# A change to a kernel

A Trainium2 kernel in raw Bass for eight cores. Each change is traced through the code before it is run; then its result is given, and at the end why.

## The reference

~~~python
import math
import jax, jax.numpy as jnp
from jax import lax
import numpy as np
D_MODEL = 1024
BATCH = 1
SEQ = 16384
DEPTH = 1
DEC_BATCH = 2
DEC_SEQ = 8192
PAST_LEN = 128
N_GROUPS = 3
WINDOWS = (128, 512, 2048)
DILATIONS = (1, 4, 16)
HEADS_PER_GROUP = 8
HEAD_DIM = 64
ATTN_WIDTH = HEADS_PER_GROUP * HEAD_DIM
QKV_WIDTH = N_GROUPS * ATTN_WIDTH
CONV_WIDTH = 512
CONV_K = 3
N_BRANCH = 2
IN_WIDTH = 3 * QKV_WIDTH + ATTN_WIDTH + 4 * CONV_WIDTH + N_BRANCH * D_MODEL
RMS_EPS = 1e-6
NEG_BIG = -1e30
kernel_name = "hybrid_dilated_attn_shortconv_encoder"
def _alibi_slopes():
    n = N_GROUPS * HEADS_PER_GROUP
    s = 2.0 ** (-8.0 * np.arange(1, n + 1) / n)
    return jnp.asarray(s.astype(np.float32).reshape(N_GROUPS, HEADS_PER_GROUP))
def _split_points():
    sizes = [QKV_WIDTH, QKV_WIDTH, QKV_WIDTH, ATTN_WIDTH,
             CONV_WIDTH, CONV_WIDTH, CONV_WIDTH, CONV_WIDTH, N_BRANCH * D_MODEL]
    return [int(v) for v in np.cumsum(sizes)[:-1]]
def _rmsnorm(x, g):
    xf = x.astype(jnp.float32)
    y = xf * lax.rsqrt(jnp.mean(xf * xf, axis=-1, keepdims=True) + RMS_EPS) * g.astype(jnp.float32)
    return y.astype(x.dtype)
def _dilated_band_attention(q, k, v, dil, radius, slopes):
    B, S, H, Dh = q.shape
    L = S // dil
    blk = radius
    nb = -(-L // blk)
    Lp = nb * blk
    def to_res(t):
        return t.reshape(B, L, dil, H, Dh).transpose(0, 2, 1, 3, 4)
    qr, kr, vr = to_res(q), to_res(k), to_res(v)
    qb = jnp.pad(qr, ((0, 0), (0, 0), (0, Lp - L), (0, 0), (0, 0))).reshape(B, dil, nb, blk, H, Dh)
    def key_windows(t):
        tp = jnp.pad(t, ((0, 0), (0, 0), (blk, blk + Lp - L), (0, 0), (0, 0)))
        tb = tp.reshape(B, dil, nb + 2, blk, H, Dh)
        return jnp.concatenate([tb[:, :, :-2], tb[:, :, 1:-1], tb[:, :, 2:]], axis=3)
    kw, vw = key_windows(kr), key_windows(vr)
    s = jnp.einsum('brnqhd,brnkhd->brhnqk', qb, kw,
                   preferred_element_type=jnp.float32) * (1.0 / math.sqrt(Dh))
    n_idx = jnp.arange(nb)[:, None, None]
    qpos = n_idx * blk + jnp.arange(blk)[None, :, None]
    kpos = (n_idx - 1) * blk + jnp.arange(3 * blk)[None, None, :]
    rel = jnp.abs(kpos - qpos)
    valid = (rel <= radius) & (kpos >= 0) & (kpos < L)
    dist = (rel * dil).astype(jnp.float32)
    bias = -slopes[:, None, None, None] * dist[None]
    s = jnp.where(valid, s + bias, NEG_BIG)
    m = jnp.max(s, axis=-1, keepdims=True)
    p = jnp.exp(s - m)
    den = jnp.sum(p, axis=-1)
    o = jnp.einsum('brhnqk,brnkhd->brnqhd', p, vw.astype(jnp.float32))
    o = o / jnp.transpose(den, (0, 1, 3, 4, 2))[..., None]
    lse = (m[..., 0] + jnp.log(den)).transpose(0, 1, 3, 4, 2)
    o = o.reshape(B, dil, Lp, H, Dh)[:, :, :L].transpose(0, 2, 1, 3, 4).reshape(B, S, H, Dh)
    lse = lse.reshape(B, dil, Lp, H)[:, :, :L].transpose(0, 2, 1, 3).reshape(B, S, H)
    return o, lse
def _layer(x, norm_g, w_in, b_gate, conv_w, w_attn_out, w_conv_out, w_o):
    B, S, _ = x.shape
    hn = _rmsnorm(x, norm_g)
    proj = jnp.einsum('bsd,de->bse', hn, w_in)
    q, k, v, z_a, hc, gb, gc, z_b, g = jnp.split(proj, _split_points(), axis=-1)
    shp = (B, S, N_GROUPS, HEADS_PER_GROUP, HEAD_DIM)
    q, k, v = q.reshape(shp), k.reshape(shp), v.reshape(shp)
    slopes = _alibi_slopes()
    outs, lses = [], []
    for gi in range(N_GROUPS):
        dil = DILATIONS[gi]
        radius = WINDOWS[gi] // (2 * dil)
        o, l = _dilated_band_attention(q[:, :, gi], k[:, :, gi], v[:, :, gi], dil, radius, slopes[gi])
        outs.append(o)
        lses.append(l)
    wts = jax.nn.softmax(jnp.stack(lses), axis=0)
    attn = jnp.einsum('gbsh,gbshd->bshd', wts, jnp.stack(outs))
    attn = attn.reshape(B, S, ATTN_WIDTH).astype(x.dtype)
    a = jnp.einsum('bsc,cd->bsd', jax.nn.silu(z_a) * attn, w_attn_out)
    u = gc * hc
    up = jnp.pad(u, ((0, 0), (1, 1), (0, 0)))
    conv = conv_w[0] * up[:, :-2] + conv_w[1] * up[:, 1:-1] + conv_w[2] * up[:, 2:]
    c = jnp.einsum('bsc,cd->bsd', jax.nn.silu(z_b) * (gb * conv), w_conv_out)
    gates = jax.nn.sigmoid(g + b_gate)
    g_a, g_c = jnp.split(gates, N_BRANCH, axis=-1)
    merged = g_a * a + g_c * c
    return x + jnp.einsum('bsd,de->bse', merged, w_o)
def setup_inputs(seed: int = 0) -> dict:
    key = jax.random.key(seed)
    ks = jax.random.split(key, 10)
    f32 = jnp.float32
    x_prompt = jax.random.normal(ks[0], (BATCH, SEQ, D_MODEL), f32)
    x_sample = jax.random.normal(ks[1], (DEC_BATCH, DEC_SEQ, D_MODEL), f32)
    norm_g = 1.0 + 0.02 * jax.random.normal(ks[2], (DEPTH, D_MODEL), f32)
    w_in = jax.random.normal(ks[3], (DEPTH, D_MODEL, IN_WIDTH), f32) * D_MODEL ** -0.5
    b_gate = 0.01 * jax.random.normal(ks[4], (DEPTH, N_BRANCH * D_MODEL), f32)
    conv_w = jax.random.normal(ks[5], (DEPTH, CONV_K, CONV_WIDTH), f32) * CONV_K ** -0.5
    w_attn_out = jax.random.normal(ks[6], (DEPTH, ATTN_WIDTH, D_MODEL), f32) * ATTN_WIDTH ** -0.5
    w_conv_out = jax.random.normal(ks[7], (DEPTH, CONV_WIDTH, D_MODEL), f32) * CONV_WIDTH ** -0.5
    w_o = jax.random.normal(ks[8], (DEPTH, D_MODEL, D_MODEL), f32) * D_MODEL ** -0.5
    final_g = 1.0 + 0.02 * jax.random.normal(ks[9], (D_MODEL,), f32)
    return {"x_prompt": x_prompt, "x_sample": x_sample, "norm_g": norm_g, "w_in": w_in,
            "b_gate": b_gate, "conv_w": conv_w, "w_attn_out": w_attn_out,
            "w_conv_out": w_conv_out, "w_o": w_o, "final_g": final_g}
def reference(x_prompt, x_sample, norm_g, w_in, b_gate, conv_w, w_attn_out, w_conv_out, w_o, final_g):
    hp, hs = x_prompt, x_sample
    for l in range(DEPTH):
        hp = _layer(hp, norm_g[l], w_in[l], b_gate[l], conv_w[l], w_attn_out[l], w_conv_out[l], w_o[l])
        hs = _layer(hs, norm_g[l], w_in[l], b_gate[l], conv_w[l], w_attn_out[l], w_conv_out[l], w_o[l])
    y_prompt = _rmsnorm(hp, final_g)
    y_sample = _rmsnorm(hs, final_g)
    return (y_prompt, y_sample)
~~~

## The kernel

This version passes the check below. Parts that the changes do not touch are left out, as marked.

~~~python
import contextlib
import numpy as np
import ml_dtypes
import concourse.bass as bass
import concourse.mybir as mybir
from concourse.bass_utils import run_bass_kernel_spmd
F32 = mybir.dt.float32
BF16 = mybir.dt.bfloat16
AF = mybir.ActivationFunctionType
ALU = mybir.AluOpType
NCORES = 8
D = 1024
INW = 9216
TOK_CORE = 4096
NOWN = 2048
XROWS = 6144
OWN0 = 1024
EPS = 1e-6
DIL = (1, 4, 16)
KTN = (17, 20, 32)
KOV = (1, 4, 16)
VB_T = 192
NT = XROWS // 128
WT = XROWS
X_BYTES = 84224
C_Q, C_K, C_V, C_ZA, C_HC, C_GB, C_GC, C_ZB, C_G = 0, 1536, 3072, 4608, 5120, 5632, 6144, 6656, 7168
CF_HB, CF_CW, CF_FL, CF_BG, CF_MH = 0, 16, 28, 32, 48
def _slopes():
    n = 24
    s = 2.0 ** (-8.0 * np.arange(1, n + 1) / n)
    return s.astype(np.float32).reshape(3, 8)
def _etab():
    sl = _slopes()
    out = np.zeros((24, 128, 256), np.float32)
    off = np.arange(128).astype(np.int64)
    for t, base in enumerate((-64, 64)):
        ad = np.abs((off[:, None] + base) - off[None, :])
        valid = ad <= 64
        for g in range(3):
            for h in range(8):
                e = np.exp((-sl[g, h] * DIL[g]) * ad.astype(np.float32)).astype(np.float32)
                out[g * 8 + h, :, t * 128:(t + 1) * 128] = np.where(valid, e, 0.0)
    return out.astype(ml_dtypes.bfloat16)
def _patterns():
    idx = np.arange(128)
    p = np.zeros((128, 2, 64), np.float32)
    p[:, 0, :] = (idx < 64)[:, None]
    p[:, 1, :] = (idx >= 64)[:, None]
    return p.astype(ml_dtypes.bfloat16).reshape(128, 128)
class View:
    def __init__(self, ap2d):
        self.t = ap2d.tensor
        self.off = ap2d.offset
        self.ps = ap2d.ap[0][0]
        self.base = ap2d
    def ap(self, col, dims, p0=0, npart=128):
        return bass.AP(self.t, self.off + p0 * self.ps + col, [[self.ps, npart]] + [list(d) for d in dims])
    def cols(self, c0, n, p0=0, npart=128):
        return self.ap(c0, [[1, n]], p0, npart)
class Signal:
    def __init__(self, name, step=1):
        self.name, self.step = name, step
        self.total, self.sent, self.at = 0, 0, {}
        self.h = None
    def plan(self, key):
        self.total += self.step
        self.at[key] = self.total
    def done(self, ins, key):
        self.sent += self.step
        assert self.at[key] == self.sent, (self.name, key)
        ins.then_inc(self.h, self.step)
class Lane:
    def __init__(self, eng, own=None):
        self.e, self.own = eng, own
        self.met, self.held, self.n = {}, None, 0
    def wait_ge(self, sig, value):
        if value <= self.met.get(sig.name, 0):
            return
        self.met[sig.name] = value
        if self.held is not None:
            self.e.wait_ge(*self.held)
        self.held = (sig.h, value)
    def do(self, ins):
        if self.held is not None:
            ins._wait_ge(*self.held)
            self.held = None
        return ins
    def start(self):
        if self.held is not None:
            self.e.wait_ge(*self.held)
            self.held = None
        return self.e
    def keep(self, ins):
        self.do(ins).then_inc(self.own.h, 1)
        self.n += 1
    def wait_kept(self):
        self.wait_ge(self.own, self.n)
TILES = [8, 9, 10, 11, 7] + list(range(12, 41)) + list(range(0, 7)) + list(range(41, 48))
UNITS = [(hp, h, g) for hp in range(4) for h in range(2) for g in (2, 1, 0)]
CONV = [(0, 0), (1, 0), (0, 1), (1, 1), (2, 0), (3, 0), (2, 1), (3, 1)]
CONV += [(ct, c) for c in range(2, 8) for ct in range(4)]
ROLES = ("hc", "gc", "zb", "gb")
WBLOCKS = []
# ... lines 104 to 112 left out
def block_of(u, what):
    hp, h, g = UNITS[u]
    return (hp * 2 + h) * 10 + (9 if what == "za" else 3 * (2 - g) + "qkv".index(what))
def stage_a():
    part = lambda k, whats, ts: [("part", k, what, t) for t in ts for what in whats]
    out = [("load", 0), ("gain",)] + [("load", i) for i in range(1, 9)] + [("consts",)]
    out += [("cw", 0, 0), ("stat", 0), ("cw", 0, 1), ("stat", 1), ("cw", 0, 2), ("norm", 0), ("tr", 0), ("ht", 0)]
    out += part(0, ["hc"], [0])
    out += [("stat", 2), ("cw", 0, 3), ("norm", 1), ("tr", 1), ("ht", 1)]
    out += part(0, ["gc"], [0]) + part(0, ["hc", "gc"], [1])
    out += [("stat", 3), ("cw", 1, 0), ("norm", 2), ("tr", 2), ("ht", 2)]
    out += part(0, ["zb"], [0, 1]) + part(0, ROLES[:3], [2])
# ... lines 125 to 142 left out
    stat, norm, moved = 9, 9, []
# ... lines 144 to 162 left out
def pieces(u):
    hp, h, g = UNITS[u]
    nload = KOV[g] if h else 0
    out = [("q", u, c) for c in range(4)]
    if g == 0:
        out += [("k", u, 128 * h + 512 * c, 512) for c in range(4)]
        if not h:
            out.append(("k", u, 2048, 128))
    else:
        out += [("k", u, 512 * c, 512) for c in range(nload // 4, KTN[g] // 4)]
    return out + [("v", u, t0, min(4, KTN[g] - t0)) for t0 in range(nload, KTN[g], 4)]
def start_unit(u):
    return [("ustart", u)], [] if UNITS[u][1] else [("save", u)]
LEAD = 4
def shares(u, n):
    first = 6 if u > 0 and UNITS[u - 1][2] == 0 else (n + 3) // 4
    rest = n - first
    return [first] + [rest * (b + 1) // 3 - rest * b // 3 for b in range(3)]
def stage_b():
    out = []
    taken, issued = [0], [4]
    def ahead(n):
        while issued[0] < min(taken[0] + n, len(WBLOCKS)):
            out.append(("w", issued[0]))
            issued[0] += 1
    def take(u):
        taken[0] += 4 if UNITS[u][2] == 0 else 3
# ... lines 190 to 194 left out
    for u, (hp, h, g) in enumerate(UNITS):
# ... lines 196 to 204 left out
        else:
# ... lines 206 to 208 left out
            work = pieces(u + 1)
        n = shares(u, len(work))
        for b in range(4):
            mine, work = work[:n[b]], work[n[b]:]
            if g == 0:
                mine.append(("za", u, b))
            fin = (u, b - 1) if g == 0 and b else (u - 1, 3) if g == 2 and u and not b else None
            out.append(("s", u, 2 * b))
            if fin and not b:
                out += [("den",) + fin, ("rec",) + fin + (0,), ("rec",) + fin + (1,)]
            out.append(("s", u, 2 * b + 1))
# ... lines 220 to 223 left out
            out += mine[:-1] + [("av", u, 2 * b)]
            if fin and b:
                out.append(("rec",) + fin + (1,))
            out += mine[-1:] + [("av", u, 2 * b + 1)]
            if b == 3:
                out += end
            if g == 0:
                out.append(("thz", u, b))
            if fin and b:
                out.append(("muls",) + fin)
    ahead(8)
    return out
def stage_c():
    last = len(UNITS) - 1
    out = [("den", last, 3), ("rec", last, 3, 0)]
    mm = [0]
    def tick(b0):
        i = mm[0]
        out.append(("out", i, b0))
        mm[0] += 1
        if i:
            out.append(("fin", i - 1))
        if i + 2 < 28:
            out.append(("x3", i + 2))
    for n in range(64):
# ... lines 249 to 254 left out
        if n + LEAD < 64:
            out += [("gate",) + divmod(n + LEAD, 8) + (j,) for j in range(2)]
        if c > 0 and dt % 2 == 1:
            tick(6)
        if dt == 7 and c + 2 < 8:
            out.append(("chunk", c + 2))
        if n == 47:
# ... lines 262 to 266 left out
STAGE_A, STAGE_B, STAGE_C = stage_a(), stage_b(), stage_c()
def x_slot(i):
    return i if i < 8 else 8 + i % 6
def halves(i):
    return [(i, 0), (i, 1)] if i == 31 else [i]
def half_cols(key):
    return (512 * key[1], 512) if isinstance(key, tuple) else (0, 1024)
class Signals:
    def __init__(self):
        self.made = []
        def S(name, step=1):
            self.made.append(Signal(name, step))
            return self.made[-1]
        self.tr = S("s_tr")
        self.cp = S("s_convproj")
        self.pj = S("s_proj")
        self.sc = S("s_scores")
        self.ov = S("s_values")
        self.gt = S("s_gateproj")
        self.br = S("s_branch")
        self.wo = S("s_outproj")
        self.sq = S("s_square")
        self.hta = S("s_hT_act")
        self.hc = S("s_hc")
        self.sz = S("s_silu")
        self.ea = S("s_edge_act")
        self.qk = S("s_qk")
        self.ex = S("s_exp")
        self.va = S("s_v_act")
        self.dn = S("s_den")
        self.th = S("s_tanh_za")
        self.tg = S("s_tanh_gate")
        self.sq2 = S("s_square_out")
        self.cst = S("s_consts")
        self.nm = S("s_norm")
        self.htd = S("s_hT_dve")
        self.u = S("s_u")
        self.gz = S("s_gz")
        self.ed = S("s_edge_dve")
        self.gcs = S("s_gcs")
        self.one = S("s_ones")
        self.vb = S("s_v")
        self.rec = S("s_reciprocal")
        self.mk = S("s_masked")
        self.oacc = S("s_acc_dve")
        self.thz = S("s_silu_za")
        self.gst = S("s_ga")
        self.sg = S("s_gated")
        self.mg = S("s_merged")
        self.xs = S("s_resid")
        self.yn = S("s_y")
        self.rstd = S("s_rstd")
        self.rstd2 = S("s_rstd_out")
        self.act_own, self.dve_own, self.pool_own = S("s_act_own"), S("s_dve_own"), S("s_pool_own")
        many = lambda name, n: [S("%s%d" % (name, i), 16) for i in range(n)]
        self.d_xa, self.d_w, self.d_cw = many("d_xa", 14), many("d_w", 8), many("d_cw", 8)
        self.d_c, self.d_c2, self.d_gb, self.d_fg = S("d_c", 16), S("d_c2", 16), S("d_gb", 16), S("d_fg", 16)
        self.d_gcs, self.d_e = many("d_gcs", 2), many("d_e", 2)
        self.d_kl, self.d_vl, self.d_ks, self.d_vs = many("d_kl", 2), many("d_vl", 2), many("d_ks", 3), many("d_vs", 3)
        self.d_gst = many("d_gst", 2)
        self.d_la, self.d_lc = many("d_la", 2), many("d_lc", 2)
        self.d_wao, self.d_wco, self.d_gx, self.d_wo = S("d_wao", 16), S("d_wco", 16), many("d_gx", 8), many("d_wo", 8)
        self.d_x3, self.d_x3l, self.d_y = many("d_x3", 4), many("d_x3l", 4), many("d_y", 5)
        self.count()
    def count(self):
        self.hT = {}
        self.conv_use, self.piece_use, self.merge_use = [], [], []
        self.step_of = {}
        self.last_piece = {}
        early = [st for st in STAGE_B if st[0] == "gate"]
        for st in STAGE_A + STAGE_B + STAGE_C:
            kind, a = st[0], st[1:]
            if kind == "load":
                self.d_xa[x_slot(a[0])].plan(a[0])
            elif kind == "gain":
# ... lines 342 to 347 left out
            elif kind == "cw":
                n = 4 * a[0] + a[1]
                (self.d_w[n] if n < 8 else self.d_cw[n - 8]).plan(("cw", n))
            elif kind == "stat":
                self.sq.plan(a[0])
                self.rstd.plan(a[0])
# ... lines 354 to 357 left out
            elif kind == "ht":
                sig = self.htd if a[0] < 9 and a[0] % 2 else self.hta
                sig.plan(a[0])
                self.hT[TILES[a[0]]] = (sig, sig.at[a[0]])
            elif kind == "conv1":
                k = a[0]
# ... lines 364 to 424 left out
            elif kind == "muls":
                self.gst.plan(a)
                self.d_gst[(len(self.gst.at) - 1) % 2].plan(a)
            elif kind == "cw1":
                self.d_wao.plan(0)
# ... lines 430 to 437 left out
            elif kind == "chunk":
                self.d_la[a[0] % 2].plan(a[0])
                self.d_lc[a[0] % 2].plan(a[0])
            elif kind == "gate":
                self.gt.plan(a)
                self.tg.plan(a)
                (self.piece_use if st in early else self.merge_use).append(st)
            elif kind == "br":
                self.br.plan(a)
                self.sg.plan(a)
                self.merge_use.append(st)
            elif kind == "merge":
                self.mg.plan(a)
            elif kind == "x3":
                self.x3_signal(a[0]).plan(a[0])
            elif kind == "out":
                self.wo.plan((a[0], 0))
                self.wo.plan((a[0], 1))
                for key in halves(a[0]):
                    self.xs.plan(key)
                    self.sq2.plan(key)
                self.rstd2.plan(a[0])
            elif kind == "fin":
                for key in halves(a[0]):
                    self.yn.plan(key)
                    self.d_y[4 if key == (31, 1) else a[0] % 4].plan(key)
        self.fin_no = {key: n for n, key in enumerate(self.gst.at)}
        self.av_no = {key: n for n, key in enumerate(self.ov.at)}
        self.av_keys = list(self.ov.at)
        self.s_no = {key: n for n, key in enumerate(self.sc.at)}
        self.s_keys = list(self.sc.at)
        self.piece_no = {key: n for n, key in enumerate(self.piece_use)}
        self.conv_no = {key: n for n, key in enumerate(self.conv_use)}
        self.merge_no = {key: n for n, key in enumerate(self.merge_use)}
        self.fin_keys = list(self.gst.at)
    def x3_signal(self, i):
        return self.d_x3l[i - 28] if i >= 28 else self.d_x3[i % 4]
    def conv_read(self, use):
        k, what = use
        sig = {"hc": self.hc, "gc": self.u, "zb": self.sz, "gb": self.gz, "edge": self.ed}[what]
        return sig, sig.at[k]
    def piece_signal(self, use):
        if use[0] == "v":
            return self.va if UNITS[use[1]][2] == 2 else self.vb
        return self.qk
    def piece_read(self, use):
        if use[0] == "za":
            return self.thz, self.thz.at[use[1:]]
        if use[0] == "gate":
            return self.tg, self.tg.at[use[1:]]
        sig = self.piece_signal(use)
        return sig, sig.at[use]
    def merge_read(self, use):
        sig = self.tg if use[0] == "gate" else self.sg
        return sig, sig.at[use[1:]]
def build_program():
    nc = bass.Bass("TRN2", target_bir_lowering=False)
    xw = nc.dram_tensor("xw", [XROWS, D], F32, kind="ExternalInput")
    w_in = nc.dram_tensor("w_in", [INW, D], F32, kind="ExternalInput")
    w_ao = nc.dram_tensor("w_ao", [512, D], F32, kind="ExternalInput")
    w_co = nc.dram_tensor("w_co", [512, D], F32, kind="ExternalInput")
    w_o = nc.dram_tensor("w_o", [D, D], F32, kind="ExternalInput")
    gvec = nc.dram_tensor("gvec", [D], F32, kind="ExternalInput")
    fgvec = nc.dram_tensor("fgvec", [D], F32, kind="ExternalInput")
    cfp_d = nc.dram_tensor("cfp", [128, 32], F32, kind="ExternalInput")
    cbf_d = nc.dram_tensor("cbf", [128, 256], BF16, kind="ExternalInput")
    et_d = nc.dram_tensor("etab", [24 * 128, 256], BF16, kind="ExternalInput")
    y_d = nc.dram_tensor("y", [TOK_CORE, D], F32, kind="ExternalOutput")
    ga_d = nc.dram_tensor("ga_s", [4 * 128, TOK_CORE], BF16)
    gc_d = nc.dram_tensor("gc_s", [4 * 128, TOK_CORE], BF16)
    k_d = [nc.dram_tensor("k_s%d" % g, [128, KOV[g] * 128], BF16) for g in range(3)]
    v_d = [nc.dram_tensor("v_s%d" % g, [128, KOV[g] * VB_T], BF16) for g in range(3)]
    S = Signals()
    with contextlib.ExitStack() as es:
        def sb(name, shape, dt):
            return es.enter_context(nc.sbuf_tensor(name, shape, dt))
# ... lines 514 to 516 left out
        X_t = sb("X", [128, X_BYTES // 2], BF16)
        cf_t = sb("cf", [128, 64], F32)
        stat_t = sb("stat", [128, 32], F32)
        cbf_t = sb("cbfs", [128, 256], BF16)
        patt_t = sb("patt", [128, 128], BF16)
        ps_t = es.enter_context(nc.psum_tensor("ps", [128, 4096], F32))
        for s in S.made:
            s.h = es.enter_context(nc.semaphore(s.name))
        hnT, wbf, etv, cf, stat = View(hnT_t[:]), View(wbf_t[:]), View(et_t[:]), View(cf_t[:]), View(stat_t[:])
        patc, patt, ident = View(cbf_t[:, 0:128]), View(patt_t[:]), View(cbf_t[:, 128:256])
        def xb(boff, nbytes, dt):
            a = X_t[:, boff // 2:(boff + nbytes) // 2]
            return View(a.bitcast(F32) if dt == F32 else a)
        def bank(b, nb=1):
            return View(ps_t[:, 512 * b:512 * (b + nb)])
        def bank_bf(b):
            return View(ps_t[:, 512 * b:512 * (b + 1)].bitcast(BF16))
# ... lines 534 to 536 left out
        U_ = [xb(40960 + 2064 * i, 2064, F32) for i in range(4)]
        GZ_ = [xb(49216 + 2056 * i, 2056, F32) for i in range(4)]
# ... lines 539 to 555 left out
        GA_ = [xb(16384, 4096, BF16), xb(40960, 4096, BF16)]
        GC_ = [xb(20480, 4096, BF16), xb(45056, 4096, BF16)]
# ... lines 558 to 563 left out
        def mrg(m, dt):
            return xb(24576 + (8 * m + dt) * 1024, 1024, BF16).base
        def tg(c, dt, j):
            return tg_[(2 * (8 * c + dt) + j) % 8]
        def conv_cols(k):
            ct, c = CONV[k]
            a0 = 1 if c == 0 else 0
            return ct, c, a0, (513 - a0 if c == 7 else 512 - a0)
        def tiles_of(g, quad, bi):
            if g == 0:
                return 4 * quad + bi, 4 * quad + bi + 1
            if g == 1:
                return 4 * bi + quad, 4 * (bi + 1) + quad
            return 4 * quad + bi, 16 + 4 * quad + bi
        def k_start(g, h):
            return OWN0 + NOWN * h - 64 * DIL[g]
        def spread(g, dst, c, per):
            if g == 0:
                return dst.ap(512 * c, [[1, 512]]), [[1, 512]]
            if g == 1:
                return dst.ap(128 * c, [[512, 4], [1, 128]]) if per else dst.ap(512 * c, [[128, 4], [1, 128]]), [[1, 4], [4, 128]]
            return dst.ap(2048 * (c // 4) + 32 * (c % 4), [[128, 16], [1, 32]]), [[1, 16], [16, 32]]
        def unit_ready(u):
            p = pieces(u)
            return [x for x in p if x[0] != "v"][-1], [x for x in p if x[0] == "v"][-1]
        SA_LAST = {b: S.conv_read([u for n, u in enumerate(S.conv_use) if (n + 1) % 6 == b][-1]) for b in range(6)}
        SA_LAST[6], SA_LAST[7] = S.hT[TILES[46]], S.hT[TILES[47]]
        PB_RING = (0, 1, 7)
        PB_LAST = {b: S.piece_read([u for n, u in enumerate(S.piece_use) if PB_RING[n % 3] == b][-1]) for b in PB_RING}
        LAST_U = len(UNITS) - 1
        def sync_program(e):
            sp = Lane(e)
            for st in STAGE_A + STAGE_B + STAGE_C:
# ... lines 597 to 694 left out
                elif kind == "fin":
                    i = a[0]
                    if i == 30:
                        for s in S.made:
                            if s.step == 16 and s.total and s not in S.d_y:
                                sp.wait_ge(s, s.total)
                    for key in halves(i):
                        c0, n = half_cols(key)
                        sp.wait_ge(S.yn, S.yn.at[key])
                        S.d_y[4 if key == (31, 1) else i % 4].done(sp.start().dma_start(
                            out=bass.AP(y_d, 128 * i * D + c0, [[D, 128], [1, n]]), in_=x3_[i].cols(c0, n)), key)
            for s in S.made:
                if s.step == 16 and s.total:
                    sp.wait_ge(s, s.total)
            sp.start()
        def gpsimd_program(e):
            po = Lane(e, S.pool_own)
            nstat = [0]
            def weights(sig, key, dst, col):
                sig.done(po.start().dma_start(out=dst, in_=bass.AP(w_in, col * D, [[D, 128], [1, D]])), key)
            def inverse_rms(sum_sig, key, out_sig):
                c0 = 3 * (nstat[0] % 8)
                nstat[0] += 1
                po.wait_ge(sum_sig, sum_sig.at[key])
                po.keep(e.tensor_scalar(out=stat.cols(c0 + 1, 1), in0=stat.cols(c0, 1), scalar1=1.0 / D,
                                        scalar2=EPS, op0=ALU.mult, op1=ALU.add))
                po.wait_kept()
                out_sig.done(po.do(e.tensor_tensor(out=stat.cols(c0 + 2, 1), in0=stat.cols(c0 + 1, 1),
                                                   in1=cf.cols(CF_MH, 1), op=ALU.pow)), key)
            po.keep(e.memset(cf.cols(CF_MH, 1), -0.5))
            for st in STAGE_A + STAGE_B + STAGE_C:
                kind, a = st[0], st[1:]
                if kind == "cw":
                    ct, j = a
                    n = 4 * ct + j
                    weights(S.d_w[n] if n < 8 else S.d_cw[n - 8], ("cw", n), cw[n].base,
                            (C_HC, C_GC, C_ZB, C_GB)[j] + ct * 128)
                elif kind == "stat":
                    inverse_rms(S.sq, a[0], S.rstd)
                elif kind == "out" and a[0] < 31:
                    inverse_rms(S.sq2, a[0], S.rstd2)
                elif kind == "out":
                    c0 = 3 * (nstat[0] % 8)
                    po.wait_ge(S.sq2, S.sq2.at[31, 0])
                    po.keep(e.tensor_scalar(out=stat.cols(30, 1), in0=stat.cols(c0, 1), scalar1=1.0 / D,
                                            scalar2=EPS, op0=ALU.mult, op1=ALU.add))
                    po.wait_ge(S.sq2, S.sq2.at[31, 1])
                    po.wait_kept()
                    po.keep(e.tensor_scalar(out=stat.cols(c0 + 1, 1), in0=stat.cols(31, 1), scalar1=1.0 / D,
                                            scalar2=stat.cols(30, 1), op0=ALU.mult, op1=ALU.add))
                    po.wait_kept()
                    S.rstd2.done(po.do(e.tensor_tensor(out=stat.cols(c0 + 2, 1), in0=stat.cols(c0 + 1, 1),
                                                       in1=cf.cols(CF_MH, 1), op=ALU.pow)), 31)
                elif kind == "w":
                    b = a[0]
                    if b < 8:
                        po.wait_ge(S.cp, S.cp.at[S.step_of[b // 4, 7], "edge"])
                    else:
                        po.wait_ge(S.pj, S.pj.at[S.last_piece[b - 8]])
                    weights(S.d_w[b % 8], b, wbf.cols((b % 8) * 1024, 1024), WBLOCKS[b])
                elif kind == "cw1":
                    po.wait_ge(S.ov, S.ov.at[LAST_U - 1, 7])
                    S.d_wao.done(po.start().dma_start(out=wao.ap(0, [[D, 4], [1, D]]),
                                                      in_=bass.AP(w_ao, 0, [[D, 128], [128 * D, 4], [1, D]])), 0)
                    S.d_wco.done(po.start().dma_start(out=wco.ap(0, [[D, 4], [1, D]]),
                                                      in_=bass.AP(w_co, 0, [[D, 128], [128 * D, 4], [1, D]])), 0)
                elif kind == "cw3":
                    po.wait_ge(S.pj, S.pj.at[unit_ready(LAST_U - 3)[1]])
                    for i in range(8):
                        dt, j = 4 + i // 2, i % 2
                        weights(S.d_gx[i], 0, gx_[i].base, C_G + 1024 * j + dt * 128)
                elif kind == "cw2":
                    po.wait_ge(S.gst, S.gst.total)
                    for dt in range(8):
                        S.d_wo[dt].done(po.start().dma_start(out=wo_[dt].base,
                                                             in_=bass.AP(w_o, dt * 128 * D, [[D, 128], [1, D]])), 0)
        def tensor_program(e):
            pe = Lane(e)
            def wait_tokens(t0, n):
                for t in range(t0 // 128, (t0 + n - 1) // 128 + 1):
                    pe.wait_ge(*S.hT[t])
            def project(bk, w, t0, n, c0=0):
                for kt in range(8):
                    ins = pe.do(e.matmul(bank(bk).cols(c0, n), lhsT=w.cols(kt * 128, 128), rhs=hnT.cols(kt * WT + t0, n),
                                         start=(kt == 0), stop=(kt == 7)))
                return ins
            def conv_bank(use):
                n = S.conv_no[use]
                if n >= 6:
                    sig, v = S.conv_read(S.conv_use[n - 6])
                    pe.wait_ge(sig, v)
                return (n + 1) % 6
            def piece_bank(use):
                n = S.piece_no[use]
                b = PB_RING[n % 3]
                sig, v = S.piece_read(S.piece_use[n - 3]) if n >= 3 else SA_LAST[b]
                pe.wait_ge(sig, v)
                return b
            def merge_bank(use):
                n = S.merge_no[use]
                b = n % 6
                if n >= 6:
                    sig, v = S.merge_read(S.merge_use[n - 6])
                elif b in PB_LAST:
                    sig, v = PB_LAST[b]
                else:
                    sig, v = S.ex, S.ex.total
                pe.wait_ge(sig, v)
                return b
            def piece_weights(b):
                pe.wait_ge(S.d_w[b % 8], S.d_w[b % 8].at[b])
                return View(wbf_t[:, (b % 8) * 1024:(b % 8 + 1) * 1024])
            def conv_weights(ct, what):
                n = 4 * ct + ROLES.index(what)
                sig = S.d_w[n] if n < 8 else S.d_cw[n - 8]
                pe.wait_ge(sig, sig.at["cw", n])
                return cw[n]
            def convolution(k, whats):
                ct, c = CONV[k]
                for what in whats:
                    wait_tokens(OWN0 + 512 * c, 512)
                    w = conv_weights(ct, what)
                    S.cp.done(project(conv_bank((k, what)), w, OWN0 + 512 * c, 512), (k, what))
            def transposes(i):
                bk = 6 + i % 2
                if i == 0:
                    pe.wait_ge(S.d_c, 16)
                if i >= 2:
                    pe.wait_ge(*S.hT[TILES[i - 2]])
                pe.wait_ge(S.nm, S.nm.at[i])
                for kt in range(8):
                    ins = pe.do(e.transpose(out=bank_bf(bk).cols(kt * 128, 128), in_=xn_[i % 4].cols(kt * 128, 128),
                                            identity=ident.base))
                S.tr.done(ins, i)
            for st in STAGE_A:
                kind, a = st[0], st[1:]
                if kind == "tr":
                    transposes(a[0])
                elif kind == "part":
                    k, what, t = a
                    ct, c = CONV[k]
# ... lines 836 to 839 left out
                    if t is None or t == 3:
                        S.cp.done(ins, (k, what))
                elif kind == "edge" or kind == "conv2" and a[0] >= 3:
                    k = a[0]
                    ct, c = CONV[k]
# ... lines 845 to 980 left out
        def scalar_program(e):
            ac = Lane(e, S.act_own)
            nstat = [0]
            def square_sum(src, out, sig, key):
                c0 = 3 * (nstat[0] % 8)
                nstat[0] += 1
                sig.done(ac.do(e.activation(out=out, in_=src, func=AF.Square, accum_out=stat.cols(c0, 1))), key)
            def copy(out, in_):
                return ac.do(e.activation(out=out, in_=in_, func=AF.Copy))
# ... lines 990 to 1026 left out
            for st in STAGE_B + STAGE_C:
                kind, a = st[0], st[1:]
                if kind in ("q", "k"):
# ... lines 1030 to 1033 left out
                    if u >= 2:
                        ac.wait_ge(S.sc, S.sc.at[u - 2, 7])
                        hp2, h2, g2 = UNITS[u - 2]
                        if kind == "k" and not h2:
                            ac.wait_ge(S.d_ks[g2], S.d_ks[g2].at[u - 2])
                    elif u == 0:
# ... lines 1040 to 1049 left out
                    S.qk.done(copy(out, bank(b).ap(0, dims)), st)
                elif kind == "v" and UNITS[a[0]][2] == 2:
                    u, t0, n = a
                    b = PB_RING[S.piece_no[st] % 3]
# ... lines 1054 to 1063 left out
                elif kind == "s":
# ... lines 1065 to 1073 left out
                    for hh in range(2):
                        ac.wait_ge(S.sc, S.sc.at[a])
                        S.ex.done(ac.do(e.activation(out=prv.cols(hh * 512, 512), in_=bank(2 + 2 * (n % 2) + hh).cols(0, 512),
                                                     func=AF.Exp, scale=0.125)), a + (hh,))
                elif kind == "den":
                    u, cc = a
# ... lines 1080 to 1085 left out
                elif kind == "za":
# ... lines 1087 to 1090 left out
                    ac.wait_ge(S.pj, S.pj.at[st])
                    S.th.done(ac.do(e.activation(out=th_[k].base, in_=bank(b).cols(0, 512), func=AF.Tanh, scale=0.5)), a)
                elif kind == "gate":
                    c, dt, j = a
                    if 8 * c + dt >= 4:
                        ac.wait_ge(S.mg, S.mg.at[divmod(8 * c + dt - 4, 8)])
                    b = PB_RING[S.piece_no[st] % 3] if st in S.piece_no else S.merge_no[st] % 6
                    ac.wait_ge(S.gt, S.gt.at[a])
                    S.tg.done(ac.do(e.activation(out=tg(c, dt, j).base, in_=bank(b).cols(0, 512), func=AF.Tanh,
                                                 bias=cf.cols(CF_HB + 8 * j + dt, 1), scale=0.5)), a)
                elif kind == "out":
                    i = a[0]
                    if i >= 1:
                        ac.wait_ge(S.sq2, S.sq2.at[i - 1])
                    if i < 31:
                        ac.wait_ge(S.xs, S.xs.at[i])
                        square_sum(x3_[i].base, junk.base, S.sq2, i)
                    else:
                        for hf, col in ((0, 3 * (nstat[0] % 8)), (1, 31)):
                            ac.wait_ge(S.xs, S.xs.at[i, hf])
                            S.sq2.done(ac.do(e.activation(out=junk.cols(512 * hf, 512), in_=x3_[i].cols(512 * hf, 512),
                                                          func=AF.Square, accum_out=stat.cols(col, 1))), (i, hf))
        def vector_program(e):
            dv = Lane(e, S.dve_own)
            nstat = [0]
            nmasked = [0]
            def inverse_rms_col():
                c0 = 3 * (nstat[0] % 8)
                nstat[0] += 1
                return stat.cols(c0 + 2, 1)
            for st in STAGE_A:
                kind, a = st[0], st[1:]
                if kind == "consts2":
                    dv.wait_ge(S.d_c2, 16)
                    dv.keep(e.tensor_scalar(out=cf.cols(CF_HB, 16), in0=cf.cols(CF_BG, 16), scalar1=0.5,
                                            scalar2=None, op0=ALU.mult))
                    dv.wait_ge(S.d_c, 16)
                    for k in range(2):
                        ins = dv.do(e.tensor_scalar(out=patt.cols(64 * k, 64), in0=patc.cols(64 * k, 64),
                                                    scalar1=cf.cols(CF_FL + 3 * k, 1), scalar2=1.0,
                                                    op0=ALU.mult, op1=ALU.add))
                    S.cst.done(ins, "patt")
                elif kind == "norm":
                    i = a[0]
# ... lines 1135 to 1137 left out
                    S.nm.done(dv.do(e.scalar_tensor_tensor(out=xn_[i % 4].base, in0=xa[x_slot(i)].base, scalar=inverse_rms_col(),
                                                           in1=gb.base, op0=ALU.mult, op1=ALU.mult)), i)
                elif kind == "ht" and a[0] < 9 and a[0] % 2:
                    i = a[0]
                    dv.wait_ge(S.tr, S.tr.at[i])
                    S.htd.done(dv.do(e.tensor_copy(out=hnT.ap(TILES[i] * 128, [[WT, 8], [1, 128]]),
                                                   in_=bank_bf(6 + i % 2).ap(0, [[128, 8], [1, 128]]))), i)
                elif kind == "conv1":
# ... lines 1146 to 1151 left out
                    S.u.done(dv.do(e.tensor_tensor(out=U.cols(2, 512), in0=bank(bg).cols(0, 512), in1=hcs.base,
                                                   op=ALU.mult)), k)
                elif kind == "conv2":
                    k = a[0]
# ... lines 1156 to 1160 left out
                    S.gz.done(dv.do(e.tensor_tensor(out=GZ.cols(1, 512), in0=bank(bb).cols(0, 512), in1=sz.base,
                                                    op=ALU.mult)), k)
                    if c in (0, 7):
                        be = (S.conv_no[k, "edge"] + 1) % 6
                        dv.wait_ge(S.ea, S.ea.at[k])
                        S.ed.done(dv.do(e.tensor_tensor(out=U.cols(1 if c == 0 else 514, 1), in0=bank(be).cols(1, 1),
                                                        in1=hcs.cols(0, 1), op=ALU.mult)), k)
                        dv.wait_ge(S.ed, S.ed.at[k])
                    cw0, cw1, cw2 = (cf.cols(CF_CW + ct * 3 + j, 1) for j in range(3))
                    cav = ca.cols(0, n)
                    dv.wait_ge(S.u, S.u.at[k])
                    dv.keep(e.tensor_scalar(out=cav, in0=U.cols(a0 + 1, n), scalar1=cw1, scalar2=None, op0=ALU.mult))
                    dv.wait_kept()
                    dv.keep(e.scalar_tensor_tensor(out=cav, in0=U.cols(a0, n), scalar=cw0, in1=cav,
                                                   op0=ALU.mult, op1=ALU.add))
                    dv.wait_kept()
                    dv.keep(e.scalar_tensor_tensor(out=cav, in0=U.cols(a0 + 2, n), scalar=cw2, in1=cav,
                                                   op0=ALU.mult, op1=ALU.add))
                    if k >= 2:
                        dv.wait_ge(S.d_gcs[k % 2], S.d_gcs[k % 2].at[k - 2])
                    dv.wait_ge(S.gz, S.gz.at[k])
                    dv.wait_kept()
                    S.gcs.done(dv.do(e.tensor_tensor(out=gcs.cols(0, n), in0=cav, in1=GZ.cols(a0, n), op=ALU.mult)), k)
                    if c < 7:
                        dv.keep(e.tensor_copy(out=U.cols(0, 2), in_=U.cols(512, 2)))
                        dv.wait_ge(S.gcs, S.gcs.at[k])
                        dv.keep(e.tensor_copy(out=GZ.cols(0, 1), in_=GZ.cols(512, 1)))
            for st in STAGE_B + STAGE_C:
                kind, a = st[0], st[1:]
                if kind == "ustart":
# ... lines 1191 to 1199 left out
                    elif u == 0:
                        dv.wait_ge(S.nm, S.nm.total)
                    dv.keep(e.memset(vb32_[u % 2].ap(32 + nload * VB_T // 2, [[VB_T // 2, nt - nload], [1, 32]]),
                                     1.0019378662109375))
                    e0 = nt - nov if h else 0
                    dv.wait_ge(S.cst, S.cst.at["patt"])
                    dv.wait_kept()
                    S.one.done(dv.do(e.tensor_copy(out=vb_[u % 2].ap(64 + VB_T * e0, [[VB_T, nov], [1, 64]]),
                                                   in_=patt.ap(64 * h, [[0, nov], [1, 64]]))), u)
                elif kind == "v" and UNITS[a[0]][2] != 2:
                    u, t0, n = a
                    b = PB_RING[S.piece_no[st] % 3]
# ... lines 1212 to 1219 left out
                elif kind == "s":
# ... lines 1221 to 1224 left out
                    for hh in range(2):
                        p = prv.ap(hh * 512, [[256, 2], [1, 256]])
                        dv.wait_ge(S.ex, S.ex.at[a + (hh,)])
                        S.mk.done(dv.do(e.tensor_tensor(
                            out=p, in0=p, in1=etv.ap((hp % 2) * 1536 + (g * 2 + hh) * 256, [[0, 2], [1, 256]]),
                            op=ALU.mult)), a + (hh,))
                elif kind == "av":
                    u, i = a
                    g = UNITS[u][2]
                    quad, j = divmod(i, 2)
                    n = S.av_no[a]
                    if i == 0 and u:
                        dv.wait_ge(S.oacc, S.oacc.at[u - 1, 7])
                    dv.wait_ge(S.ov, S.ov.at[a])
# ... lines 1239 to 1241 left out
                    else:
# ... lines 1243 to 1246 left out
                        S.oacc.done(dv.do(e.tensor_tensor(out=out, in0=bank(6).ap(0, [[256, 2], [1, 256]]), in1=out,
                                                          op=ALU.add)), a)
                elif kind == "thz":
                    k = S.fin_no[a] % 2
                    b = PB_RING[S.piece_no[("za",) + a] % 3]
                    dv.wait_ge(S.th, S.th.at[a])
                    S.thz.done(dv.do(e.scalar_tensor_tensor(out=th_[k].base, in0=th_[k].base, scalar=1.0,
                                                            in1=bank(b).cols(0, 512), op0=ALU.add, op1=ALU.mult)), a)
                elif kind == "rec":
                    u, cc, hf = a
# ... lines 1257 to 1259 left out
                elif kind == "muls":
# ... lines 1261 to 1265 left out
                    dv.wait_ge(S.rec, S.rec.at[u, cc, 1])
                    dv.keep(e.tensor_tensor(out=rsc.cols(0, 512, 0, 64), in0=acc.cols(cc * 512, 512, 0, 64),
                                            in1=rsc.cols(0, 512, 0, 64), op=ALU.mult))
                    dv.keep(e.tensor_tensor(out=rsc.cols(0, 512, 64, 64), in0=acc.cols(NOWN + cc * 512, 512, 64, 64),
                                            in1=rsc.cols(0, 512, 64, 64), op=ALU.mult))
                    dv.wait_ge(S.thz, S.thz.at[a])
                    if n >= 2:
                        dv.wait_ge(S.d_gst[k], S.d_gst[k].at[S.fin_keys[n - 2]])
                    dv.wait_kept()
                    S.gst.done(dv.do(e.scalar_tensor_tensor(out=gst_[k].base, in0=rsc.base, scalar=0.5, in1=th.base,
                                                            op0=ALU.mult, op1=ALU.mult)), a)
                elif kind == "br":
                    c, dt, j = a
# ... lines 1279 to 1281 left out
                    dv.wait_ge(S.br, S.br.at[a])
                    S.sg.done(dv.do(e.scalar_tensor_tensor(out=t.base, in0=t.base, scalar=1.0, in1=bank(b).cols(0, 512),
                                                           op0=ALU.add, op1=ALU.mult)), a)
                elif kind == "merge":
                    c, dt = a
                    if c >= 2:
                        dv.wait_ge(S.wo, S.wo.at[4 * (c - 2) + 3, 1])
                    else:
                        dv.wait_ge(S.ov, S.ov.total)
                    dv.wait_ge(S.sg, S.sg.at[c, dt, 1])
                    S.mg.done(dv.do(e.tensor_tensor(out=mrg(c % 2, dt), in0=tg(c, dt, 0).base, in1=tg(c, dt, 1).base,
                                                    op=ALU.add)), a)
                elif kind == "out":
                    i, b0 = a
                    x3 = x3_[i]
                    dv.wait_ge(S.x3_signal(i), S.x3_signal(i).at[i])
                    for key in halves(i):
                        c0, n = half_cols(key)
                        dv.wait_ge(S.wo, S.wo.at[key if i == 31 else (i, 1)])
                        S.xs.done(dv.do(e.scalar_tensor_tensor(out=x3.cols(c0, n), in0=bank(b0, 2).cols(c0, n), scalar=0.5,
                                                               in1=x3.cols(c0, n), op0=ALU.mult, op1=ALU.add)), key)
                elif kind == "fin":
                    i = a[0]
                    x3 = x3_[i]
                    dv.wait_ge(S.d_fg, 16)
                    dv.wait_ge(S.rstd2, S.rstd2.at[i])
                    rms = inverse_rms_col()
                    for key in halves(i):
                        c0, n = half_cols(key)
                        S.yn.done(dv.do(e.scalar_tensor_tensor(out=x3.cols(c0, n), in0=x3.cols(c0, n), scalar=rms,
                                                               in1=fgV.cols(c0, n), op0=ALU.mult, op1=ALU.mult)), key)
        with nc.Block() as block:
            block.sync(sync_program)
            block.scalar(scalar_program)
            block.vector(vector_program)
            block.tensor(tensor_program)
            block.gpsimd(gpsimd_program)
        for s in S.made:
            assert s.name.endswith("_own") or s.sent == s.total, s.name
    return nc
_CACHE = {}
def _core_layout():
    lay = []
    for c in range(4):
        lay.append((0, 4096 * c, 16384))
    for b in range(2):
        for c in range(2):
            lay.append((1 + b, 4096 * c, 8192))
    return lay
# ... lines 1331 to 1352 left out
    for (sid, t0, S) in lay:
# ... lines 1354 to 1372 left out
~~~

## The check

Each version is built for the chip and then run in the instruction-level simulator with its race detector on. The run must end, and the outputs must be finite and agree with the reference within bounds. A version can fail by a data race, a semaphore race, a deadlock, NaN or inf, wrong values, a read of memory that it has not written, or a refusal by the build. The simulator fills memory that was never written with NaN and refuses most reads of bytes that still belong to an earlier tile. The race detector takes semaphore waits and drains, with what follows from them, as order. Queue order serves between TensorE's matmuls and transposes, except in the row-tile case below; on another engine it does not order a compute instruction's write after an earlier compute instruction's read, whatever the distance. It also counts as data races, when nothing orders them, two engines on one PSUM bank and 32-partition quadrant, reads included; two matmuls from different row tiles of one tiling mode into one bank and quadrant; and two Pool instructions in which different Q7 cores both read or both write the same 16 partitions, the cores being counted from each operand's start partition. A wait on an engine's compute instruction covers its earlier compute instructions. Most reads of SBUF or PSUM bytes last written under another tensor's name are refused, padding included.

## Change 1, to the kernel above

~~~diff
--- before.py
+++ after.py
@@ -24,7 +24,7 @@
 WT = XROWS
 X_BYTES = 84224
 C_Q, C_K, C_V, C_ZA, C_HC, C_GB, C_GC, C_ZB, C_G = 0, 1536, 3072, 4608, 5120, 5632, 6144, 6656, 7168
-CF_HB, CF_CW, CF_FL, CF_BG, CF_MH = 0, 16, 28, 32, 48
+CF_HB, CF_CW, CF_FL, CF_BG, CF_MH, CF_EPS = 0, 16, 28, 32, 48, 49
 def _slopes():
     n = 24
     s = 2.0 ** (-8.0 * np.arange(1, n + 1) / n)
@@ -297,6 +297,7 @@
         self.th = S("s_tanh_za")
         self.tg = S("s_tanh_gate")
         self.sq2 = S("s_square_out")
+        self.rms = S("s_rms_out")
         self.cst = S("s_consts")
         self.nm = S("s_norm")
         self.htd = S("s_hT_dve")
@@ -315,8 +316,11 @@
         self.mg = S("s_merged")
         self.xs = S("s_resid")
         self.yn = S("s_y")
+        self.part = S("s_first_half_out")
         self.rstd = S("s_rstd")
         self.rstd2 = S("s_rstd_out")
+        self.eps = S("s_eps")
+        self.eps.plan(0)
         self.act_own, self.dve_own, self.pool_own = S("s_act_own"), S("s_dve_own"), S("s_pool_own")
         many = lambda name, n: [S("%s%d" % (name, i), 16) for i in range(n)]
         self.d_xa, self.d_w, self.d_cw = many("d_xa", 14), many("d_w", 8), many("d_cw", 8)
@@ -456,7 +460,12 @@
                 for key in halves(a[0]):
                     self.xs.plan(key)
                     self.sq2.plan(key)
-                self.rstd2.plan(a[0])
+                if a[0] < 28:
+                    self.rstd2.plan(a[0])
+                else:
+                    self.rms.plan(a[0])
+                if a[0] == 31:
+                    self.part.plan(a[0])
             elif kind == "fin":
                 for key in halves(a[0]):
                     self.yn.plan(key)
@@ -722,6 +731,7 @@
                 out_sig.done(po.do(e.tensor_tensor(out=stat.cols(c0 + 2, 1), in0=stat.cols(c0 + 1, 1),
                                                    in1=cf.cols(CF_MH, 1), op=ALU.pow)), key)
             po.keep(e.memset(cf.cols(CF_MH, 1), -0.5))
+            S.eps.done(po.do(e.memset(cf.cols(CF_EPS, 1), EPS)), 0)
             for st in STAGE_A + STAGE_B + STAGE_C:
                 kind, a = st[0], st[1:]
                 if kind == "cw":
@@ -731,20 +741,8 @@
                             (C_HC, C_GC, C_ZB, C_GB)[j] + ct * 128)
                 elif kind == "stat":
                     inverse_rms(S.sq, a[0], S.rstd)
-                elif kind == "out" and a[0] < 31:
+                elif kind == "out" and a[0] < 28:
                     inverse_rms(S.sq2, a[0], S.rstd2)
-                elif kind == "out":
-                    c0 = 3 * (nstat[0] % 8)
-                    po.wait_ge(S.sq2, S.sq2.at[31, 0])
-                    po.keep(e.tensor_scalar(out=stat.cols(30, 1), in0=stat.cols(c0, 1), scalar1=1.0 / D,
-                                            scalar2=EPS, op0=ALU.mult, op1=ALU.add))
-                    po.wait_ge(S.sq2, S.sq2.at[31, 1])
-                    po.wait_kept()
-                    po.keep(e.tensor_scalar(out=stat.cols(c0 + 1, 1), in0=stat.cols(31, 1), scalar1=1.0 / D,
-                                            scalar2=stat.cols(30, 1), op0=ALU.mult, op1=ALU.add))
-                    po.wait_kept()
-                    S.rstd2.done(po.do(e.tensor_tensor(out=stat.cols(c0 + 2, 1), in0=stat.cols(c0 + 1, 1),
-                                                       in1=cf.cols(CF_MH, 1), op=ALU.pow)), 31)
                 elif kind == "w":
                     b = a[0]
                     if b < 8:
@@ -1110,6 +1108,15 @@
                             ac.wait_ge(S.xs, S.xs.at[i, hf])
                             S.sq2.done(ac.do(e.activation(out=junk.cols(512 * hf, 512), in_=x3_[i].cols(512 * hf, 512),
                                                           func=AF.Square, accum_out=stat.cols(col, 1))), (i, hf))
+                    if i >= 28:
+                        c0 = 3 * ((nstat[0] if i == 31 else nstat[0] - 1) % 8)
+                        part, bias = (stat.cols(c0, 1), cf.cols(CF_EPS, 1)) if i < 31 else (stat.cols(31, 1), stat.cols(30, 1))
+                        if i == 31:
+                            ac.wait_ge(S.part, S.part.at[i])
+                        ac.wait_ge(S.eps, 1)
+                        ac.wait_ge(S.sq2, S.sq2.at[halves(i)[-1]])
+                        S.rms.done(ac.do(e.activation(out=stat.cols(c0 + 1, 1), in_=part, func=AF.Sqrt, bias=bias,
+                                                      scale=1.0 / D)), i)
         def vector_program(e):
             dv = Lane(e, S.dve_own)
             nstat = [0]
@@ -1300,11 +1307,21 @@
                         dv.wait_ge(S.wo, S.wo.at[key if i == 31 else (i, 1)])
                         S.xs.done(dv.do(e.scalar_tensor_tensor(out=x3.cols(c0, n), in0=bank(b0, 2).cols(c0, n), scalar=0.5,
                                                                in1=x3.cols(c0, n), op0=ALU.mult, op1=ALU.add)), key)
+                    if i == 31:
+                        dv.wait_ge(S.sq2, S.sq2.at[i, 0])
+                        S.part.done(dv.do(e.tensor_scalar(out=stat.cols(30, 1), in0=stat.cols(3 * (nstat[0] % 8), 1),
+                                                          scalar1=1.0 / D, scalar2=EPS, op0=ALU.mult, op1=ALU.add)), i)
                 elif kind == "fin":
                     i = a[0]
                     x3 = x3_[i]
                     dv.wait_ge(S.d_fg, 16)
-                    dv.wait_ge(S.rstd2, S.rstd2.at[i])
+                    if i < 28:
+                        dv.wait_ge(S.rstd2, S.rstd2.at[i])
+                    else:
+                        c0 = 3 * (nstat[0] % 8)
+                        dv.wait_ge(S.rms, S.rms.at[i])
+                        dv.keep(e.reciprocal(out=stat.cols(c0 + 2, 1), in_=stat.cols(c0 + 1, 1)))
+                        dv.wait_kept()
                     rms = inverse_rms_col()
                     for key in halves(i):
                         c0, n = half_cols(key)
~~~

### Trace

1. The hunks in order.
- Constants: `CF_EPS = 49`, a column of `cf` (64 F32 columns).
- Signals: `rms`, `part` and `eps` (step 1), with `eps.plan(0)` in the constructor.
- `count`: `rstd2` is planned for tiles below 28, `rms` for 28 to 31, `part` for 31.
- Pool: memset of `cf` column 49. The rsqrt chain now serves "out" only below 28, and the special block for 31 is removed.
- ACT: for i >= 28 a Sqrt writes `stat` column c0+1. For 31 the input is column 31 and the bias is column 30.
- DVE "out" 31: a `tensor_scalar` writes column 30 from `stat.cols(3 * (nstat[0] % 8), 1)`.
- DVE "fin" from 28: a reciprocal takes column c0+1 to c0+2.

2. Is column 49 free and written before it is read? `cfp` has 32 columns. The constant fields that are not computed in the kernel are CW 16..27, FL 28..31 and BG 32..47, which is exactly 32 columns at 16..47. The DMA that loads them is not printed, but the count fits. HB 0..15 is computed on DVE, and Pool writes column 48. Column 49 is written by `S.eps.done(po.do(e.memset(...)), 0)`, and ACT runs `ac.wait_ge(S.eps, 1)` before the Sqrt. The two memsets touch different bytes. Closed.

3. Do planned and sent counts agree? `rstd2` has 28 plans, and Pool sends for `a[0] < 28`, which is 28. `rms` has 4 plans and ACT sends at 28, 29, 30 and 31. `part` has 1 and 1, `eps` 1 and 1. `rstd` is unchanged. The final assertion `s.sent == s.total` holds for these. Four-byte operands in SBUF with a [128,1] bias are legal for an ACTIVATE, per the Trainium skill's ScalarE page. Closed.

4. Slots on ACT. The prologue makes 48 squares, one per stat, since NT = 6144/128 = 48. Some of those lines are left out. "out" i therefore starts with nstat = 48 + i, and `square_sum` increments it.
- Tile 28: slot 76 % 8 = 4, column 12. After the increment the Sqrt uses (77 - 1) % 8 = 4, so c0 = 12 and it writes column 13.
- Tile 30: slot 78 % 8 = 6, column 18; the Sqrt writes column 19.
- Tile 31: no increment; nstat is 79, slot 7, column 21. The first half accumulates into column 21 and the second into column 31. The Sqrt writes column 22.
These agree among themselves.

5. Does ACT read its own accumulators safely? The Sqrt waits on `S.sq2.at[halves(i)[-1]]`, which is the square of tile i, or of (31, 1). The Trainium skill's VectorE page warns that a ScalarE accumulator output used as the next op's scale is read stale without a semaphore. This wait supplies one.

6. Does ACT's write of column 13 race with tile 20, the previous user of slot 4? Pool wrote and read column 13 for tile 20 before `rstd2` 20. DVE's fin 20 waited for that, and DVE's later `xs` 28 is awaited by ACT before the square of 28. The chain orders Pool's accesses before the Sqrt. The same spacing of eight covers 29 to 31.

7. Does the DVE reciprocal into column 14 race with DVE's own read of it in fin 20? Queue order alone would not serve. Here, though, fin 20 precedes `xs` 28, ACT waits for `xs` 28, and the reciprocal waits for `rms` 28, so the read is finished. The value then goes through `dv.keep` and `dv.wait_kept()` before it is a scalar. Closed.

8. Slots on DVE. `inverse_rms_col` increments once per norm and once per fin. Before fin i nstat is 48 + i.
- fin 28: 76 % 8 = 4, c0 = 12; reads 13, writes 14, then the scalar is column 14. Agrees with ACT.
- fin 31: 79 % 8 = 7, c0 = 21; reads 22, writes 23. Agrees.
"fin" is consistent.

9. Which slot does the new "out" 31 line use? The expression is `stat.cols(3 * (nstat[0] % 8), 1)`, and "out" on DVE does not advance nstat. In `tick` the order is `out.append(("out", i, b0))` and then `out.append(("fin", i - 1))`. So when out 31 is reached by a tick, fins 0 to 29 have run, and fin 30 comes next. DVE's nstat is 48 + 30 = 78, slot 6, column 18. ACT put the first half of tile 31 in column 21 by step 4. The removed Pool block used Pool's own counter, which advanced at each "out" and so was 79 there; DVE's counter trails by one.

10. Is the order certain? The loop makes ticks for c = 1..7 at four odd dt, which is 28, tiles 0 to 27. The tail that issues 28 to 31 is in the left-out lines 262 to 266. `tick` is the printed issuer of "out" with the fin of the previous tile after it, and the x3 limit `i + 2 < 28` shows that it also anticipates the late tiles. The finding depends on the tail using it.

11. What is in column 18? It is the whole sum of squares of tile 30, written by ACT. DVE waits on `S.sq2.at[31, 0]`, which is later on ACT, so the read is ordered and initialised. No race or NaN arises. Column 30 becomes ssq30/1024 + EPS. The Sqrt adds ssq(31, second half)/1024, so the mean square holds one full tile's rows plus half of another's: about 1.5 times the right value when rows have similar energy. The reciprocal scales the last tile's 128 rows by about 0.82 on every core.

12. Deadlock around out 31? DVE sends `xs` (31,0) and (31,1), then waits for `sq2` (31,0). ACT needs `xs` (31,0) and the earlier `sq2` 30, whose producer has no wait on fin 30. ACT then waits for `part`, which DVE sends before fin 31 waits for `rms` 31. No cycle. Column 30 is written once and ACT waits for `part`.

13. Weighing. Signals, legality and orders hold. The one fault is the index in DVE's "out" 31 line, which takes column 18 in place of column 21 under tick's order, on every schedule. The forecast is finite but wrong values in the last 128 rows of each core, with the left-out tail of `stage_c` as the remaining doubt.

Verdict before the run: it gives wrong values (chance of passing: 10 in 100).

### Result

The version gave wrong values.

~~~text
output 0 (1, 16384, 1024): relative error 3.264e-02 (under 2e-2 is asked for); farthest at (0, 3989, 793): 2.5992958545684814 for 3.600973129272461
output 1 (2, 8192, 1024): relative error 3.294e-02 (under 2e-2 is asked for); farthest at (0, 3975, 360): 1.9221352338790894 for 3.4986495971679688
~~~

## Trying a fix

Step 9 found it. Positions 3989 and 3975 lie in 3968..4095, tile 31 of a core. Scaling those rows by 0.82 gives 0.18 / sqrt(32), about 0.032, matching 3.264e-02 and 3.294e-02. `NT + i` names column 21 whatever the order of fin 30.

~~~diff
--- before.py
+++ after.py
@@ -1310,5 +1310,5 @@
                     if i == 31:
                         dv.wait_ge(S.sq2, S.sq2.at[i, 0])
-                        S.part.done(dv.do(e.tensor_scalar(out=stat.cols(30, 1), in0=stat.cols(3 * (nstat[0] % 8), 1),
+                        S.part.done(dv.do(e.tensor_scalar(out=stat.cols(30, 1), in0=stat.cols(3 * ((NT + i) % 8), 1),
                                                           scalar1=1.0 / D, scalar2=EPS, op0=ALU.mult, op1=ALU.add)), i)
                 elif kind == "fin":
~~~

With `NT` 48 and i 31 the index is 79 % 8 = 7, so DVE reads column 21, which ACT filled before `sq2` (31, 0). The existing wait orders that read, and nothing writes the column afterwards. No count, buffer or semaphore changes. The remaining risk is that the left-out prologue makes other than 48 squares, or that another small error was hidden; the size of the reported errors speaks against both. Chance of passing: 94 in 100.

The patched version passed the check.

The run confirms that the index alone was the fault: with the single line naming column 21 the version passes, though the patched version was not run on a chip. The patch cures the fault, adds no wait and gives up no part of the change. It leans on the left-out prologue of ACT making 48 squares, which the pass bears out. The printed lines show no other place with this slip.

## Why change 1 failed

The deciding rule is the code's: each engine's `nstat` is its own count, and, used as it stands, it names a tile's slot only at a step where that engine has advanced it once for every earlier tile. The passing kernel was protected because its special block for tile 31 ran on Pool, whose counter advanced at each earlier "out". DVE's counter advances at "fin" and so trails by one at that point.

The two farthest elements are scaled by 0.72 and 0.55, further than the typical row. The factor differs by row, since it depends on the energy of tile 30's row on the same partition against that of tile 31's row, which the message does not show. The read is ordered, so a chip would compute the same wrong rows.

The trace in hindsight. The forecast was right. Step 9 decided it, with column 18 against column 21, and step 11 gave the typical factor that the reported relative errors bear out. Step 10 rested on the left-out tail of `stage_c` for the order of out 31 and fin 30; the messages support that order, and the patched version's single altered index settles that the column was the fault. The signal, ordering and deadlock steps (3 to 8 and 12) are supported by the patched version, which keeps all those lines.

To carry over. When a computation moves from one engine's program to another's and keeps an index from a local counter such as `nstat`, recount that counter at the new place, since the engines may advance it at different steps ("out" on Pool, "fin" on DVE).
